# Two modulated layers with delta-rule, recurrent and differential-attention branches and FFN

A Trainium2 kernel in Tile, and a series of changes to it. Each change is traced through the code, then its result is given.

The kernel runs two layers on feature-major tiles of 128 partitions: 512 tokens in layer 0 and, for the outputs, the last 256 in layer 1. The weights of input `w` come in 128-column slabs through the `wr` ring and are split into high and low float32r parts, and `gemm` adds three products per block in a PSUM bank. The eight banks are shared by tag, two for `mm`, two for `pg` and four for `dn`; SBUF is divided by pools and nested scopes whose tags are rings of slots. Modulation vectors come from 24 `mod_unit` calls, four before the first layer and the others placed between the projections and gemms. Data dependencies between tiles order the engines, and a tile's slot is handed on once all accesses to it are done.

## The inputs

The reference program's inputs, by name, type and shape:

~~~text
x: float32 [1, 256, 1024]
c: float32 [1, 1024]
ctx: float32 [1, 256, 1024]
c_ctx: float32 [1024]
w_mod: float32 [2, 1024, 6144]
b_mod: float32 [2, 6144]
norm_mix: float32 [2, 1024]
norm_ffn: float32 [2, 1024]
w_in: float32 [2, 1024, 7696]
dn_conv: float32 [2, 4, 1536]
dn_a_log: float32 [2, 2, 4]
dn_dt_bias: float32 [2, 2, 4]
dn_norm: float32 [2, 128]
lru_conv_w: float32 [2, 4, 512]
lru_conv_b: float32 [2, 512]
lru_wa: float32 [2, 2, 8, 64, 64]
lru_ba: float32 [2, 2, 512]
lru_wi: float32 [2, 2, 8, 64, 64]
lru_bi: float32 [2, 2, 512]
lru_lambda: float32 [2, 2, 512]
da_lambda: float32 [2, 4, 64]
da_norm: float32 [2, 128]
w_branch: float32 [2, 3, 512, 1024]
w_out: float32 [2, 1024, 1024]
w_ffn_gate: float32 [2, 1024, 2816]
w_ffn_up: float32 [2, 1024, 2816]
w_ffn_down: float32 [2, 2816, 1024]
norm_final: float32 [1024]
~~~

## The kernel

This version passes the check below.

~~~python
import math
from contextlib import ExitStack
import numpy as np
import concourse.bass as bass
import concourse.tile as tile
from concourse import mybir
F32 = mybir.dt.float32
F32R = mybir.dt.float32r
F16 = mybir.dt.float16
AF = mybir.ActivationFunctionType
ALU = mybir.AluOpType
AX = mybir.AxisListType
PSUM = bass.MemoryType.PSUM
DRAM = bass.MemoryType.DRAM
L = 2
D = 1024
T = 512
H = 4
FF = 2816
NF = FF // 128
LEVELS = (1, 2, 4, 8, 16, 32)
CTX, LAT, ALL = slice(0, 256), slice(256, 512), slice(0, 512)
_V = {}
_n = 0
for _name, _w in (("nm", 8), ("nf", 8), ("bm", 48), ("dcw", 48), ("lcw", 16), ("lcb", 4), ("lba", 8), ("lbi", 8),
                  ("lam", 8), ("dnn", 1), ("dan", 1), ("dtb", 1), ("alog", 1)):
    _V[_name] = _n
    _n += _w
NVL = _n
_C = {"nfin": 2 * NVL, "sgn": 2 * NVL + 8, "eps6": 2 * NVL + 9, "eps5": 2 * NVL + 10, "lnh": 2 * NVL + 11,
      "lnq": 2 * NVL + 12, "one": 2 * NVL + 13, "tiny": 2 * NVL + 14}
NV = 2 * NVL + 15
NF32 = 768
NK = NF32 + 2 * len(LEVELS) * 128
def _consts():
    c = np.zeros((128, NK), np.float32)
    i = np.arange(128)
    J, II = i[:, None], i[None, :]
    c[:, 0:128] = np.eye(128)
    c[:, 128:256] = 1.0
    inv = (np.float32(10000.0) ** (-np.arange(16, dtype=np.float32) / np.float32(16))).astype(np.float32)
    t = np.arange(256)
    pos = np.stack([t // 64, t % 64], 0).astype(np.float32)
    p = i % 64
    ang = (pos[p // 32] * inv[p % 16][:, None]).astype(np.float32)
    c[:, 256:512] = np.cos(ang)
    c[:, 512:768] = np.sin(ang) * np.where((p % 32) < 16, -1.0, 1.0)[:, None]
    for d in range(2):
        for n, b in enumerate(LEVELS):
            lo, hi = (J, II) if d == 0 else (II, J)
            m = -(((lo // (2 * b)) == (hi // (2 * b))) & ((lo // b) % 2 == 0) & ((hi // b) % 2 == 1)).astype(np.float32)
            if n == 0:
                m = m + np.eye(128, dtype=np.float32)
            c[:, NF32 + (d * len(LEVELS) + n) * 128:][:, :128] = m
    return c
W_AB, W_K, W_Q, W_V = 0, 1, 5, 9
W_LX, W_DQ, W_DK, W_DV = 13, 17, 21, 25
W_Z, W_LY, W_G = 29, 33, 37
W_BR = W_G + 24
W_OUT = W_BR + 12
W_FF = W_OUT + 8
W_DN = W_FF + 2 * NF
NW = W_DN + 24
def _layout(x, c, ctx, c_ctx, w_mod, b_mod, norm_mix, norm_ffn, w_in, dn_conv, dn_a_log, dn_dt_bias, dn_norm,
            lru_conv_w, lru_conv_b, lru_wa, lru_ba, lru_wi, lru_bi, lru_lambda, da_lambda, da_norm, w_branch, w_out,
            w_ffn_gate, w_ffn_up, w_ffn_down, norm_final):
    a = {}
    h = np.concatenate([ctx[0], x[0]], 0)
    a["hin"] = np.ascontiguousarray(h.T.reshape(8, 128, T).transpose(1, 0, 2))
    cc = np.zeros((128, 8, 32), np.float32)
    cc[:, :, 0] = c[0].reshape(8, 128).T
    cc[:, :, 1] = c_ctx.reshape(8, 128).T
    a["cc"] = cc
    a["wmod"] = w_mod
    def fm(v):
        return v.reshape(-1, 128).T
    vec = np.zeros((128, NV), np.float32)
    for l in range(L):
        def put(name, val):
            vec[:, l * NVL + _V[name]:][:, :val.shape[1]] = val
        put("nm", fm(norm_mix[l]))
        put("nf", fm(norm_ffn[l]))
        put("bm", fm(b_mod[l]))
        put("dcw", dn_conv[l].reshape(4, 12, 128).transpose(2, 1, 0).reshape(128, 48))
        put("lcw", lru_conv_w[l].reshape(4, 4, 128).transpose(2, 1, 0).reshape(128, 16))
        put("lcb", fm(lru_conv_b[l]))
        put("lba", fm(lru_ba[l]))
        put("lbi", fm(lru_bi[l]))
        put("lam", fm(lru_lambda[l]))
        put("dnn", fm(dn_norm[l]))
        put("dan", fm(da_norm[l]))
        for d in range(2):
            vec[d * 32:d * 32 + 4, l * NVL + _V["dtb"]] = dn_dt_bias[l, d]
            vec[d * 32:d * 32 + 4, l * NVL + _V["alog"]] = dn_a_log[l, d]
    vec[:, _C["nfin"]:][:, :8] = fm(norm_final)
    vec[:64, _C["sgn"]] = 1.0
    vec[64:, _C["sgn"]] = -1.0
    vec[:, _C["eps6"]] = 1e-6
    vec[:, _C["eps5"]] = 1e-5
    vec[:, _C["lnh"]] = math.log(0.5)
    vec[:, _C["lnq"]] = math.log(0.5) - 0.5 * math.log(128.0)
    vec[:, _C["one"]] = 1.0
    vec[:, _C["tiny"]] = 1e-30
    a["vec"] = vec
    a["cst"] = _consts()
    a["dal"] = np.ascontiguousarray(da_lambda.reshape(L, 1, 256))
    gw = np.zeros((L, 128, 2, 2, 4, 128), np.float32)
    for n, w in enumerate((lru_wa, lru_wi)):
        for g in range(8):
            o = (g % 2) * 64
            gw[:, o:o + 64, n, :, g // 2, o:o + 64] = w[:, :, g].transpose(0, 2, 1, 3)
    a["gw"] = gw.reshape(L, 128, 2048)
    w = np.zeros((L, NW, 128, 8, 128), np.float32)
    def cols(m):
        n = m.shape[1] // 128
        return m.reshape(-1, 128, n, 128).transpose(2, 1, 0, 3)
    for l in range(L):
        wi = w_in[l]
        ab = np.zeros((D, 128), np.float32)
        for d in range(2):
            ab[:, d * 32:d * 32 + 4] = wi[:, 2048 + 4 * d:2052 + 4 * d]
            ab[:, 64 + d * 32:68 + d * 32] = wi[:, 2056 + 4 * d:2060 + 4 * d]
        w[l, W_AB] = cols(ab)[0]
        for at, c0, n in ((W_K, 512, 4), (W_Q, 0, 4), (W_V, 1024, 4), (W_LX, 2064, 4), (W_DQ, 3088, 4), (W_DK, 3600, 4),
                          (W_DV, 4112, 4), (W_Z, 1536, 4), (W_LY, 2576, 4), (W_G, 4624, 24)):
            w[l, at:at + n] = cols(wi[:, c0:c0 + n * 128])
        br = w_branch[l].reshape(3, 4, 128, 4, 2, 128)
        w[l, W_BR:W_BR + 12] = br.transpose(3, 0, 2, 4, 1, 5).reshape(12, 128, 8, 128)
        w[l, W_OUT:W_OUT + 8] = cols(w_out[l])
        w[l, W_FF:W_FF + 2 * NF:2] = cols(w_ffn_gate[l])
        w[l, W_FF + 1:W_FF + 2 * NF:2] = cols(w_ffn_up[l])
        dn = np.zeros((8, 128, 24, 128), np.float32)
        dn[:, :, :NF] = cols(w_ffn_down[l])
        w[l, W_DN:W_DN + 24] = dn.reshape(8, 128, 3, 8, 128).transpose(0, 2, 1, 3, 4).reshape(24, 128, 8, 128)
    a["w"] = w.reshape(L, NW, 128, 1024)
    return a
def build(tc, I, out, dbg=None):
    nc = tc.nc
    V, S, G, PE, SP = nc.vector, nc.scalar, nc.gpsimd, nc.tensor, nc.sync
    es = ExitStack()
    def pool(name, bufs=1, **k):
        return es.enter_context(tc.tile_pool(name=name, bufs=bufs, **k))
    cp = pool("cp")
    wp = pool("wp")
    up = pool("up", 8)
    hp = pool("hp", 2)
    dp = pool("dp", 1, space=DRAM)
    pp = pool("pp", 1, space=PSUM)
    uid = [0]
    def nm(s):
        uid[0] += 1
        return f"{s}_{uid[0]}"
    def tap(name, ap):
        if dbg is not None:
            dbg(name, ap)
    BANKS = {"mm": 2, "pg": 2, "dn": 4}
    def bank(tag="dn", dt=F32):
        return pp.tile([128, 512], dt, tag=tag, name=nm(tag), bufs=BANKS[tag])
    def v4(t):
        return t.rearrange("p (a b) -> p a b", a=4)
    def scope(name, side=None):
        p = tc.tile_pool(name=nm(name), bufs=1, side=side, reuse_waits="tile")
        q = p.__enter__()
        return q, lambda: p.__exit__(None, None, None)
    cst = cp.tile([128, NF32], F32, name="cst")
    vec = cp.tile([128, NV], F32, name="vec")
    s_act = cp.tile([128, 8, 32], F32, name="s_act")
    ident = cst[:, 0:128]
    ones = cst[:, 128:256]
    cos, sin = cst[:, 256:512], cst[:, 512:768]
    nlv = len(LEVELS)
    id16 = cp.tile([128, 128], F16, name="id16")
    id256 = cp.tile([128, 128], F16, name="id256")
    def vc(l, name, j=0, n=1):
        o = l * NVL + _V[name] + j
        return vec[:, o:o + n]
    def cc(name, n=1):
        return vec[:, _C[name]:_C[name] + n]
    def bc4(ap):
        return ap.unsqueeze(1).to_broadcast([128, 4, 128])
    how = {"hi": S, "lo": V}
    def slab(l, n, units=8):
        r32 = wp.tile([128, 8, 128], F32, tag="wr", name=nm("wr"), bufs=3)
        hi = wp.tile([128, 8, 128], F32R, tag="wh", name=nm("wh"), bufs=3)
        lo = wp.tile([128, 8, 128], F32R, tag="wl", name=nm("wl"), bufs=2)
        with tc.high_priority(offset=400):
            SP.dma_start(r32[:, :units], I["w"][l, n].rearrange("p (k c) -> p k c", k=8)[:, :units])
            if how["hi"] is S:
                S.copy(hi[:, :units], r32[:, :units])
            else:
                how["hi"].tensor_copy(hi[:, :units], r32[:, :units])
            how["lo"].tensor_tensor(lo[:, :units], in0=r32[:, :units], in1=hi.bitcast(F32)[:, :units], op=ALU.subtract)
        return hi, lo
    def gemm(ps, w, ks, xs, tk, first=True, last=True):
        hi, lo = w
        n = len(ks)
        for i, k in enumerate(ks):
            xh, xl = xs[i]
            PE.matmul(ps, lhsT=hi[:, k], rhs=xh[:, tk], start=first and i == 0, stop=False)
            PE.matmul(ps, lhsT=hi[:, k], rhs=xl[:, tk], start=False, stop=False)
            PE.matmul(ps, lhsT=lo[:, k], rhs=xh[:, tk], start=False, stop=last and i == n - 1)
    def split(y, hi, lo, eng=None):
        S.copy(hi, y)
        (eng or G).tensor_tensor(lo, in0=y, in1=hi.bitcast(F32), op=ALU.subtract)
        return hi, lo
    modT = [cp.tile([128, 48, 2], F32, name=f"modT{l}") for l in range(L)]
    amod = [[cp.tile([128, 8, 2], F32, name=f"am{l}{j}") for j in range(2)] for l in range(L)]
    gmod = [[cp.tile([128, 8, 2], F32, name=f"gm{l}{j}") for j in range(2)] for l in range(L)]
    def mod_unit(l, q):
        ps = bank("mm")
        for kk in range(4):
            t = wp.tile([128, 2, 512], F32, tag="wr", name=nm("wm"), bufs=3)
            SP.dma_start(t, I["wmod"][l, kk * 256:(kk + 1) * 256, q * 512:(q + 1) * 512].rearrange("(a p) c -> p a c", p=128))
            for a in range(2):
                k = 2 * kk + a
                j = k % 4
                PE.matmul(ps[32 * j:32 * j + 32], lhsT=s_act[:, k], rhs=t[:, a], start=k < 4, stop=k >= 4,
                          tile_position=(0, 32 * j))
        ev = wp.tile([128, 512], F32, tag="wr", name=nm("modev"), bufs=3)
        S.copy(ev, ps)
        pt = v4(bank("mm"))
        for b in range(4):
            PE.transpose(pt[:, b], ev[:, b * 128:(b + 1) * 128], ident)
        o = modT[l][:, q * 4:(q + 1) * 4]
        V.tensor_reduce(o, in_=pt.rearrange("p b (j m) -> p b m j", m=32)[:, :, 0:2], op=ALU.add, axis=AX.X)
        V.tensor_tensor(o, in0=o, in1=vc(l, "bm", q * 4, 4).unsqueeze(2).to_broadcast([128, 4, 2]), op=ALU.add)
        if q in (3, 9):
            i = q // 9
            V.scalar_tensor_tensor(amod[l][i], in0=modT[l][:, 8 + 24 * i:16 + 24 * i], scalar=1.0, op0=ALU.add, op1=ALU.mult,
                                   in1=vc(l, ("nm", "nf")[i], 0, 8).unsqueeze(2).to_broadcast([128, 8, 2]))
        if q in (5, 11):
            i = q // 11
            V.tensor_scalar(gmod[l][i], in0=modT[l][:, 16 + 24 * i:24 + 24 * i], scalar1=0.5, scalar2=None, op0=ALU.mult)
    HALVES = {0: ((CTX, 1), (LAT, 0)), 256: ((LAT, 0),)}
    def rms(h, tk, p):
        acc = p.tile([128, 512], F32, tag="nacc", name=nm("nacc"))
        for k in range(8):
            if k == 0:
                S.activation(acc[:, tk], h[k][:, tk], AF.Square)
                continue
            sq = p.tile([128, 512], F32, tag="nsq", name=nm("nsq"), bufs=2)
            S.activation(sq[:, tk], h[k][:, tk], AF.Square)
            V.tensor_tensor(acc[:, tk], in0=acc[:, tk], in1=sq[:, tk], op=ALU.add)
        ps = bank()
        PE.matmul(ps[:, tk], lhsT=ones, rhs=acc[:, tk], start=True, stop=True)
        rs = p.tile([128, 512], F32, tag="nrs", name=nm("nrs"))
        S.activation(rs[:, tk], ps[:, tk], AF.Ln, scale=1.0 / D, bias=cc("eps6"))
        S.activation(rs[:, tk], rs[:, tk], AF.Exp, scale=-0.5)
        return rs
    def norm_mod(h, l, which, tk, p):
        rs = rms(h, tk, p)
        res = []
        for k in range(8):
            t = p.tile([128, 512], F32, tag="nt", name=nm("nt"), bufs=2)
            (V if k % 2 == 0 else G).tensor_tensor(t[:, tk], in0=h[k][:, tk], in1=rs[:, tk], op=ALU.mult)
            hi = up.tile([128, 512], F32R, tag="uh", name=nm("uh"))
            lo = up.tile([128, 512], F32R, tag="ul", name=nm("ul"))
            for sl, i in HALVES[tk.start]:
                a = amod[l][which][:, k, i:i + 1]
                b = modT[l][:, which * 24 + k, i:i + 1]
                V.tensor_scalar(t[:, sl], in0=t[:, sl], scalar1=a, scalar2=b, op0=ALU.mult, op1=ALU.add)
            S.copy(hi[:, tk], t[:, tk])
            (G if k % 2 == 0 else V).tensor_tensor(lo[:, tk], in0=t[:, tk], in1=hi.bitcast(F32)[:, tk], op=ALU.subtract)
            res.append((hi, lo))
        return res
    hd = dp.tile([128, 8, 512], F32, name="hd")
    def new_h():
        t = [hp.tile([128, 4, 512], F32, tag="h", name=nm("h")) for _ in range(2)]
        return [t[k // 4][:, k % 4] for k in range(8)]
    sp, done_sp = scope("st")
    s_in = sp.tile([128, 8, 32], F32, name="s_in")
    S.dma_start(s_in, I["cc"])
    S.dma_start(vec, I["vec"])
    S.dma_start(cst, I["cst"][:, 0:NF32])
    h = new_h()
    for k in range(8):
        S.dma_start(h[k], I["hin"][:, k])
    S.activation(s_act, s_in, AF.Tanh, scale=0.5)
    V.scalar_tensor_tensor(s_act, in0=s_act, scalar=1.0, in1=s_in, op0=ALU.add, op1=ALU.mult)
    V.tensor_scalar(s_act, in0=s_act, scalar1=0.5, scalar2=None, op0=ALU.mult)
    V.tensor_copy(id16, ident)
    V.tensor_scalar(id256, in0=ident, scalar1=256.0, scalar2=None, op0=ALU.mult)
    for q in range(4):
        mod_unit(0, q)
    u = norm_mod(h, 0, 0, ALL, sp)
    done_sp()
    mods = [(l, q) for l in range(L) for q in range(12)][4:]
    def next_mod():
        if mods:
            mod_unit(*mods.pop(0))
    for l in range(L):
        full = l == 0
        W = 512 if full else 256
        TK = slice(512 - W, 512)
        O = slice(0, W)
        lam0 = 0.8 - 0.6 * math.exp(-0.3 * l)
        for k in range(8):
            tap(f"u{l}", u[k][0].bitcast(F32))
        mp, done_mp = scope("mix")
        oacc = mp.tile([128, 4, W], F32, name=nm("oacc"))
        fp, done_fp = scope("fil")
        xq, done_x = scope("cv")
        def f4(w=512, dtype=F32):
            return fp.tile([128, 4, 512], dtype, tag="f4", name=nm("f"), bufs=3)[:, :, :w]
        rot = ["mm"]
        def proj(n, tk):
            ps = bank(rot[0])
            rot.append(rot.pop(0))
            w = tk.stop - tk.start
            gemm(ps[:, :w], slab(l, n), range(8), u, tk)
            return ps[:, :w]
        def rstd4(x, w, scale, bias, lnc, p):
            ps = bank()[:, :w]
            for j in range(4):
                sq = p.tile([128, 512], F32, tag="sq", name=nm("sq"), bufs=2)[:, :w]
                G.tensor_tensor(sq, in0=x[:, j], in1=x[:, j], op=ALU.mult)
                PE.matmul(ps[32 * j:32 * j + 32], lhsT=ones[:, 0:32], rhs=sq, start=True, stop=True, tile_position=(0, 32 * j))
            rs = p.tile([128, 512], F32, tag="rs", name=nm("rs"), bufs=1)[:, :w]
            S.activation(rs, ps, AF.Ln, scale=scale, bias=bias)
            S.activation(rs, rs, AF.Exp, scale=-0.5, **({} if lnc is None else {"bias": lnc}))
            rd = dp.tile([4, 512], F32, tag="rd", name=nm("rd"), bufs=2)
            SP.dma_start(rd[:, :w], rs[0:128:32])
            r4 = p.tile([128, 4, 512], F32, tag="r4", name=nm("r4"), bufs=1)[:, :, :w]
            SP.dma_start(r4, rd[:, :w].partition_broadcast(128))
            return r4
        sm = cp.tile([128, 32], F32, tag="sm", name=nm("sm"), bufs=2)
        nal, sp4, dnw, daw = sm[:, 0:1], sm[:, 1:9], sm[:, 9:10], sm[:, 10:11]
        hba, hbi = sm[:, 11:19], sm[:, 19:27]
        S.activation(nal, vc(l, "alog"), AF.Exp)
        V.tensor_scalar(nal, in0=nal, scalar1=-1.0, scalar2=None, op0=ALU.mult)
        V.tensor_scalar(dnw, in0=vc(l, "dnn"), scalar1=0.5, scalar2=None, op0=ALU.mult)
        V.tensor_scalar(daw, in0=vc(l, "dan"), scalar1=1.0 - lam0, scalar2=None, op0=ALU.mult)
        V.tensor_scalar(hba, in0=vc(l, "lba", 0, 8), scalar1=0.5, scalar2=None, op0=ALU.mult)
        V.tensor_scalar(hbi, in0=vc(l, "lbi", 0, 8), scalar1=0.5, scalar2=None, op0=ALU.mult)
        def softplus(x, tmp):
            e, uu, ln, iu = tmp
            S.activation(e, x, AF.Abs)
            S.activation(e, e, AF.Exp, scale=-1.0)
            V.tensor_scalar(uu, in0=e, scalar1=1.0, scalar2=None, op0=ALU.add)
            S.activation(ln, uu, AF.Ln)
            S.activation(iu, ln, AF.Exp, scale=-1.0)
            V.scalar_tensor_tensor(uu, in0=uu, scalar=-1.0, in1=e, op0=ALU.add, op1=ALU.subtract)
            V.tensor_tensor(uu, in0=uu, in1=iu, op=ALU.mult)
            V.scalar_tensor_tensor(ln, in0=x, scalar=0.0, in1=ln, op0=ALU.max, op1=ALU.add)
            V.tensor_tensor(x, in0=ln, in1=uu, op=ALU.subtract)
        dn, done_dn = scope("dn")
        pa, done_pa = scope("pa")
        def tt(tag, w=512):
            return pa.tile([128, 512], F32, tag=tag, name=nm(tag), bufs={"ta": 2, "tb": 3, "tc": 2}[tag])[:, :w]
        def dt(tag, bufs, dtype=F32):
            return dn.tile([128, 4, 128], dtype, tag=tag, name=nm(tag), bufs=bufs)
        def conv(ps, w, bias, y):
            n = ps.shape[1] // 256
            xp = xq.tile([128, 2, 260], F32, tag="xp", name=nm("xp"), bufs=2)[:, :n]
            pv = ps.rearrange("p (s t) -> p s t", t=256)
            yv = y.rearrange("p (s t) -> p s t", t=256)
            G.memset(xp[:, :, 0:1], 0.0)
            G.memset(xp[:, :, 257:259], 0.0)
            S.copy(xp[:, :, 1:257], pv)
            if bias is None:
                S.activation(yv, pv, AF.Copy, scale=w[:, 1:2])
            else:
                S.activation(yv, pv, AF.Identity, scale=w[:, 1:2], bias=bias)
            for j in (0, 2, 3):
                V.scalar_tensor_tensor(yv, in0=xp[:, :, j:j + 256], scalar=w[:, j:j + 1], in1=yv, op0=ALU.mult, op1=ALU.add)
        how.update(hi=V, lo=G)
        rot[:] = ["mm", "pg"]
        ps = proj(W_AB, ALL)
        spx = tt("tc")
        V.tensor_scalar(spx, in0=ps, scalar1=cc("sgn"), scalar2=vc(l, "dtb"), op0=ALU.mult, op1=ALU.add)
        def qkv(n, j, tk, s):
            w = tk.stop - tk.start
            y, th = tt("ta", w), tt("tb", w)
            conv(proj(n, tk), vc(l, "dcw", 4 * j, 4), None, y)
            S.activation(th, y, AF.Tanh, scale=0.5)
            V.scalar_tensor_tensor(s, in0=th, scalar=1.0, in1=y, op0=ALU.add, op1=ALU.mult)
        def l2(s, w, lnc):
            r4 = rstd4(s, w, 0.25, cc("eps6"), lnc, pa)
            V.tensor_tensor(s, in0=s, in1=r4, op=ALU.mult)
        kn = hp.tile([128, 4, 512], F32, tag="h", name=nm("kn"))
        qn = hp.tile([128, 4, 512], F32, tag="h", name=nm("qn"))[:, :, O]
        for j in range(4):
            qkv(W_K + j, 4 + j, ALL, kn[:, j])
        gr = tt("tc")
        softplus(spx, [tt("ta"), tt("tb"), tt("tb"), gr])
        V.tensor_scalar(spx, in0=spx, scalar1=nal, scalar2=None, op0=ALU.mult)
        S.copy(gr, spx)
        rmask = tt("tb")
        G.memset(rmask, 1.0)
        G.memset(rmask[0:32, 0:512:128], 0.0)
        G.memset(rmask[32:64, 127:512:128], 0.0)
        V.tensor_tensor_scan(gr[0:4], data0=rmask[0:4], data1=spx[0:4], initial=0.0, op0=ALU.mult, op1=ALU.add)
        V.tensor_tensor_scan(gr[32:36, ::-1], data0=rmask[32:36, ::-1], data1=spx[32:36, ::-1], initial=0.0,
                             op0=ALU.mult, op1=ALU.add)
        gd = dp.tile([8, 512], F32, tag="gd", name=nm("gd"), bufs=2)
        S.dma_start(gd[0:4], gr[0:4])
        S.dma_start(gd[4:8], gr[32:36])
        pt = v4(bank())
        for c in range(4):
            PE.transpose(pt[:, c], gr[:, c * 128:(c + 1) * 128], ident)
        bcol = dn.tile([128, 4, 2, 4], F32, name=nm("bcol"))
        ecol = dn.tile([128, 4, 2, 4], F32, name=nm("ecol"))
        colt = v4(tt("ta"))
        S.copy(colt, pt)
        cv = colt.rearrange("p c (q r) -> p c q r", r=32)
        V.tensor_tensor(bcol, in0=cv[:, :, 2:4, 0:4], in1=cv[:, :, 0:2, 0:4], op=ALU.subtract)
        S.activation(ecol, cv[:, :, 0:2, 0:4], AF.Exp)
        V.tensor_scalar(ecol, in0=ecol, scalar1=-1.0, scalar2=None, op0=ALU.mult)
        lv = dn.tile([128, 2, nlv, 128], F16, name=nm("lv"))
        lvv = lv.rearrange("p d n c -> p (d n c)")
        for o in range(0, 2 * nlv * 128, 512):
            t = tt("tb")
            S.dma_start(t, I["cst"][:, NF32 + o:NF32 + o + 512])
            G.tensor_copy(lvv[:, o:o + 512], t)
        l2(kn, 512, cc("lnh"))
        for j in range(4):
            qkv(W_Q + j, j, TK, qn[:, j])
        l2(qn, W, cc("lnq"))
        sv = [pa.tile([128, 512], F32, tag="sv", name=nm("sv"), bufs=4) for _ in range(4)]
        for j in range(4):
            qkv(W_V + j, 8 + j, ALL, sv[j])
        vtok = []
        for c in range(4):
            pt = v4(bank())
            for j in range(4):
                PE.transpose(pt[:, j], sv[j][:, c * 128:(c + 1) * 128], ident)
            t = dt("vtok", 4)
            S.activation(t, pt, AF.Copy, scale=0.5)
            vtok.append(t)
        for j in range(4):
            tap(f"kn{l}", kn[:, j])
        for j in range(4):
            tap(f"qn{l}", qn[:, j])
        rot[:] = ["mm"]
        done_pa()
        pa, done_pa = scope("pc")
        LAST = ((0, 3), (1, 2))
        NG, NI = 4, 2
        def ct(tag, bufs, dtype=F32):
            return pa.tile([128, 4, 128], dtype, tag=tag, name=nm(tag), bufs=bufs)
        gg = [[{}, {}] for _ in range(4)]
        def spans(c):
            return slice(c * 128, (c + 1) * 128), slice(c * 128 - TK.start, (c + 1) * 128 - TK.start)
        def prep(c):
            tk, tq = spans(c)
            need_o = full or c >= 2
            for d in range(2):
                g = gg[c][d]
                end = 127 if d == 0 else 0
                rg = v4(tt("ta"))
                S.dma_start(rg, gd[4 * d:4 * d + 4, tk].partition_broadcast(128))
                sc = pa.tile([128, 4, 2], F32, tag="sc", name=nm("sc"), bufs=8)
                V.tensor_tensor(sc[:, :, 1], in0=bcol[:, c, d], in1=rg[:, :, end], op=ALU.add)
                er = v4(tt("tb"))
                S.activation(er, rg, AF.Exp)
                S.activation(sc[:, :, 1], sc[:, :, 1], AF.Exp)
                G.tensor_copy(sc[:, :, 0], er[:, :, end])
                g["sc"] = sc
                yield
                if need_o:
                    g["qs"] = ct("qs", NG)
                    G.tensor_tensor(g["qs"], in0=qn[:, :, tq], in1=er, op=ALU.mult)
                G.affine_select(rg, in_=rg, pattern=[[0, 4], [1 - 2 * d, 128]], base=0, channel_multiplier=2 * d - 1,
                                compare_op=ALU.is_ge, fill=-1e30)
                g["db"] = v4(tt("tc"))
                for j in range(4):
                    S.activation(g["db"][:, j], rg[:, j], AF.Exp, bias=bcol[:, c, d, j:j + 1])
                yield
            pk = v4(bank("pg"))
            for j in range(4):
                PE.matmul(pk[:, j], lhsT=kn[:, j, tk], rhs=kn[:, j, tk], start=True, stop=True)
            for d in range(2):
                g = gg[c][d]
                g["c0"] = ct("c0", NI)
                V.tensor_tensor(g["c0"], in0=pk, in1=g["db"], op=ALU.mult)
                G.affine_select(g["c0"], in_=g["c0"], pattern=[[0, 4], [-1, 128]], base=0, channel_multiplier=1,
                                compare_op=ALU.not_equal, fill=1.0)
                yield
            if need_o:
                pq = v4(bank("pg"))
                for j in range(4):
                    PE.matmul(pq[:, j], lhsT=kn[:, j, tk], rhs=qn[:, j, tq], start=True, stop=True)
                for d in range(2):
                    g = gg[c][d]
                    g["qk"] = ct("qk", NG)
                    V.tensor_tensor(g["qk"], in0=pq, in1=g["db"], op=ALU.mult)
                yield
            pt = v4(bank("pg"))
            for j in range(4):
                PE.transpose(pt[:, j], kn[:, j, tk], ident)
            for d in range(2):
                if (d, c) not in LAST:
                    g = gg[c][d]
                    g["ko"] = ct("ko", NG)
                    for j in range(4):
                        S.activation(g["ko"][:, j], pt[:, j], AF.Copy, scale=g["sc"][:, j, 1:2])
            yield
        def mm4(lhs, rhs):
            p = v4(bank())
            for j in range(4):
                PE.matmul(p[:, j], lhsT=lhs[:, j], rhs=rhs[:, j], start=True, stop=True)
            return p
        def turn(y):
            p = v4(bank("dn", F16))
            for j in range(4):
                PE.transpose(p[:, j], y[:, j], id16)
            return p
        def invert(d, c):
            g = gg[c][d]
            c0 = g["c0"]
            c16 = ct("c16", NI, F16)
            V.tensor_copy(c16, c0)
            y, x = ct("y16", NI, F16), ct("x16", NI, F16)
            V.tensor_tensor(y, in0=c16, in1=bc4(lv[:, d, 0]), op=ALU.mult)
            yield
            S.copy(x, turn(y))
            yield
            for n in range(1, nlv):
                m = ct("am", NI, F16)
                V.tensor_tensor(m, in0=c16, in1=bc4(lv[:, d, n]), op=ALU.mult)
                t1 = ct("t16", NI, F16)
                V.tensor_tensor(t1, in0=mm4(m, x), in1=bc4(ident), op=ALU.add)
                yield
                px = mm4(y, t1)
                py = mm4(t1, y)
                S.copy(x, px)
                S.copy(y, py)
                yield
            a, b = ((0, 64), (64, 0))[d]
            A, B = slice(a, a + 64), slice(b, b + 64)
            p = v4(bank())
            for j in range(4):
                PE.matmul(p[B, j, A], lhsT=c16[A, j, B], rhs=x[A, j, A], start=True, stop=True, tile_position=(a, b))
            t1 = ct("t16", NI, F16)
            S.activation(t1[B, :, A], p[B, :, A], AF.Copy, scale=-1.0)
            yield
            p = v4(bank())
            for j in range(4):
                PE.matmul(p[A, j, B], lhsT=t1[B, j, A], rhs=y[B, j, B], start=True, stop=True, tile_position=(b, a))
            S.copy(y[A, :, B], p[A, :, B])
            yield
            x0 = ct("x32", NI)
            S.copy(x0, turn(y))
            yield
            p = mm4(c0, x0)
            r, rl = ct("t16", NI, F16), ct("rl", NI, F16)
            V.scalar_tensor_tensor(x0, in0=p, scalar=-256.0, in1=bc4(id256), op0=ALU.mult, op1=ALU.add)
            S.copy(r, x0)
            V.tensor_tensor(rl, in0=x0, in1=r, op=ALU.subtract)
            yield
            p = v4(bank())
            for j in range(4):
                PE.matmul(p[:, j], lhsT=r[:, j], rhs=y[:, j], start=True, stop=False)
                PE.matmul(p[:, j], lhsT=rl[:, j], rhs=y[:, j], start=False, stop=True)
            y1 = ct("y32", NG)
            z = ct("am", NI, F16)
            S.copy(z, p)
            V.scalar_tensor_tensor(y1, in0=p, scalar=1.0 / 256, in1=y, op0=ALU.mult, op1=ALU.add)
            yield
            V.scalar_tensor_tensor(y1, in0=mm4(r, z), scalar=1.0 / 65536, in1=y1, op0=ALU.mult, op1=ALU.add)
            g["y"] = y1
            yield
        st = [None, None]
        done = set()
        def scan(d, *cs):
            for c in cs:
                g = gg[c][d]
                tk, tq = spans(c)
                s = st[d]
                if s is None:
                    r = vtok[c]
                else:
                    r = v4(tt("ta"))
                    p = mm4(kn[:, :, tk], s)
                    for j in range(4):
                        V.scalar_tensor_tensor(r[:, j], in0=p[:, j], scalar=ecol[:, c, d, j:j + 1], in1=vtok[c][:, j],
                                               op0=ALU.mult, op1=ALU.add)
                    yield
                w = v4(tt("tb"))
                S.copy(w, mm4(g["y"], r))
                yield
                if (d, c) not in LAST:
                    pn = mm4(g["ko"], w)
                if full or c >= 2:
                    po = v4(bank())
                    for j in range(4):
                        PE.matmul(po[:, j], lhsT=w[:, j], rhs=g["qk"][:, j], start=True, stop=s is None)
                        if s is not None:
                            PE.matmul(po[:, j], lhsT=s[:, j], rhs=g["qs"][:, j], start=False, stop=True)
                if (d, c) not in LAST:
                    if s is None:
                        st[d] = s = ct(f"s{d}", 1)
                        S.copy(s, pn)
                    else:
                        for j in range(4):
                            V.scalar_tensor_tensor(s[:, j], in0=s[:, j], scalar=g["sc"][:, j, 0:1], in1=pn[:, j],
                                                   op0=ALU.mult, op1=ALU.add)
                yield
                if full or c >= 2:
                    if c in done:
                        V.tensor_tensor(oacc[:, :, tq], in0=po, in1=oacc[:, :, tq], op=ALU.add)
                    else:
                        S.copy(oacc[:, :, tq], po)
                        done.add(c)
                yield
        def together(*gens):
            gens = list(gens)
            while gens:
                for g in list(gens):
                    try:
                        next(g)
                    except StopIteration:
                        gens.remove(g)
        together(prep(0))
        together(invert(0, 0), invert(1, 0), prep(1))
        together(invert(0, 1), invert(1, 1), scan(0, 0), prep(2))
        together(scan(0, 1), scan(1, 1, 0), invert(0, 2), invert(1, 2), prep(3))
        together(scan(0, 2), invert(0, 3), invert(1, 3))
        together(scan(0, 3), scan(1, 3, 2))
        for j in range(4):
            tap(f"o{l}", oacc[:, j])
        lx, dq, dk = f4(), f4(W), f4()
        def rope(ps, t):
            w = ps.shape[1]
            if w == 512:
                S.copy(t[:, CTX], ps[:, CTX])
            ps, t = ps[:, w - 256:], t[:, w - 256:]
            r1, r2 = [xq.tile([128, 256], F32, tag=f"ro{i}", name=nm("ro")) for i in range(2)]
            S.copy(r1, ps)
            V.stream_shuffle(r2, r1, mask=[(i + 16) % 32 for i in range(32)])
            V.tensor_tensor(r1, in0=ps, in1=cos, op=ALU.mult)
            G.tensor_tensor(r2, in0=r2, in1=sin, op=ALU.mult)
            G.tensor_tensor(t, in0=r1, in1=r2, op=ALU.add)
        how.update(hi=S, lo=G)
        for j in range(4):
            conv(proj(W_LX + j, ALL), vc(l, "lcw", 4 * j, 4), vc(l, "lcb", j), lx[:, j])
            tap(f"lx{l}", lx[:, j])
        for at, t4, tk in ((W_DQ, dq, TK), (W_DK, dk, ALL)):
            for j in range(4):
                rope(proj(at + j, tk), t4[:, j])
                tap(f"dqk{l}", t4[:, j])
        done_pa()
        done_dn()
        done_x()
        gp, done_g = scope("g", "right")
        def gates(m):
            res = []
            for n in range(3):
                ps = proj(W_G + n * 8 + m, TK)
                t = gp.tile([128, W], F32, tag="gt", name=nm("gt"), bufs=10 if full else 24)
                S.activation(t, ps, AF.Tanh, scale=0.5)
                res.append(t)
            return res
        cq, done_c = scope("c")
        def ct(tag, bufs, w=512):
            return cq.tile([128, w], F32, tag=tag, name=nm(tag), bufs=bufs)
        r4 = rstd4(oacc, W, 1.0 / 128, cc("eps6"), None, cq)
        V.scalar_tensor_tensor(oacc, in0=oacc, scalar=dnw, in1=r4, op0=ALU.mult, op1=ALU.mult)
        how.update(hi=V, lo=G)
        rot[:] = ["mm"]
        V.tensor_scalar(sp4, in0=vc(l, "lam", 0, 8), scalar1=-1.0, scalar2=None, op0=ALU.mult)
        softplus(sp4, [ct(f"sl{i}", 1, 8) for i in range(4)])
        V.tensor_scalar(sp4, in0=sp4, scalar1=-4.0, scalar2=None, op0=ALU.mult)
        hs = gp.tile([128, 4, 512], F32, name=nm("hs"))
        def lru(d):
            gw = cq.tile([128, 2, 4, 128], F32, tag="gw", name=nm("gw"), bufs=1)
            SP.dma_start(gw, I["gw"][l].rearrange("p (n d j c) -> p n d j c", n=2, d=2, j=4)[:, :, d])
            a, b = [hp.tile([128, 4, 512], F32, tag="h", name=nm("lab")) for _ in range(2)]
            for j in range(4):
                e = d * 4 + j
                for t, n, hb in ((a, 0, hba), (b, 1, hbi)):
                    p = bank("pg")
                    PE.matmul(p, lhsT=gw[:, n, j], rhs=lx[:, j], start=True, stop=True)
                    S.activation(t[:, j], p, AF.Tanh, scale=0.5, bias=hb[:, e:e + 1])
            V.scalar_tensor_tensor(b, in0=b, scalar=1.0, in1=lx, op0=ALU.add, op1=ALU.mult)
            for j in range(4):
                e = d * 4 + j
                S.activation(a[:, j], a[:, j], AF.Exp, scale=sp4[:, e:e + 1], bias=sp4[:, e:e + 1])
            q = cq.tile([128, 4, 512], F32, tag="r4", name=nm("lq"), bufs=1)
            G.tensor_tensor(q, in0=a, in1=a, op=ALU.mult)
            V.tensor_scalar(q, in0=q, scalar1=-1.0, scalar2=1.0, op0=ALU.mult, op1=ALU.add)
            S.activation(q, q, AF.Ln, bias=cc("tiny"))
            S.activation(q, q, AF.Exp, scale=0.5, bias=cc("lnh"))
            G.tensor_tensor(b, in0=b, in1=q, op=ALU.mult)
            for j in range(4):
                if d == 0:
                    V.tensor_tensor_scan(hs[:, j], data0=a[:, j], data1=b[:, j], initial=0.0, op0=ALU.mult, op1=ALU.add)
                    continue
                ho = ct("ho", 1)
                V.tensor_tensor_scan(ho[:, 255::-1], data0=a[:, j, 255::-1], data1=b[:, j, 255::-1], initial=0.0,
                                     op0=ALU.mult, op1=ALU.add)
                V.tensor_tensor_scan(ho[:, :255:-1], data0=a[:, j, :255:-1], data1=b[:, j, :255:-1],
                                     initial=ho[:, 0:1], op0=ALU.mult, op1=ALU.add)
                G.tensor_tensor(hs[:, j, TK], in0=hs[:, j, TK], in1=ho[:, TK], op=ALU.add)
        lru(0)
        lru(1)
        da = ct("da", 1, 256)
        S.dma_start(da, I["dal"][l].partition_broadcast(128))
        lm = ct("lm", 1, 128)
        ls = ct("ls", 1, 4)
        dv4 = da.rearrange("p (a b c) -> p a b c", a=2, b=2)
        V.tensor_tensor(lm.rearrange("p (a c) -> p a c", a=2), in0=dv4[:, :, 0], in1=dv4[:, :, 1], op=ALU.mult)
        V.tensor_reduce(ls[:, 0:2], in_=lm.rearrange("p (a c) -> p a c", a=2), op=ALU.add, axis=AX.X)
        S.activation(ls[:, 0:2], ls[:, 0:2], AF.Exp)
        V.tensor_tensor(ls[:, 2:3], in0=ls[:, 1:2], in1=ls[:, 0:1], op=ALU.subtract)
        nlam = ls[:, 3:4]
        V.tensor_scalar(nlam, in0=ls[:, 2:3], scalar1=-lam0, scalar2=None, op0=ALU.add)
        dvt = []
        for j in range(4):
            t = ct("dv", 1)
            S.copy(t, proj(W_DV + j, ALL))
            pt = v4(bank())
            for c in range(4):
                PE.transpose(pt[:, c], t[:, c * 128:(c + 1) * 128], ident)
            t = v4(ct("dvt", 4))
            S.copy(t, pt)
            dvt.append(t)
        scale = 64 ** -0.5
        qz = cq.tile([128, 2, W], F32, name=nm("qz"))
        G.memset(qz, 0.0)
        def unit(j, qt, z, o):
            nk = 2 if qt < 2 else 4
            keys = slice(0, nk * 128)
            tq = slice(qt * 128 - TK.start, (qt + 1) * 128 - TK.start)
            s12 = []
            mx = cq.tile([128, 2], F32, tag="mx", name=nm("mx"), bufs=3)
            sm2 = cq.tile([128, 4], F32, tag="sm2", name=nm("sm2"), bufs=3)
            for i in range(2):
                p = bank("pg")
                PE.matmul(p[:, keys], lhsT=z[:, i, tq], rhs=dk[:, j, keys], start=True, stop=True)
                V.tensor_reduce(mx[:, i:i + 1], in_=p[:, keys], op=ALU.max, axis=AX.X)
                s12.append(p)
            V.tensor_scalar(mx, in0=mx, scalar1=-scale, scalar2=None, op0=ALU.mult)
            pe = []
            for i in range(2):
                e = ct(f"pe{i}", 2)
                S.activation(e[:, keys], s12[i][:, keys], AF.Exp, scale=scale, bias=mx[:, i:i + 1],
                             accum_out=sm2[:, i:i + 1])
                pe.append(e)
            V.reciprocal(sm2[:, 2:4], sm2[:, 0:2])
            V.tensor_scalar(pe[1][:, keys], in0=pe[1][:, keys], scalar1=sm2[:, 3:4], scalar2=nlam, op0=ALU.mult,
                            op1=ALU.mult)
            V.scalar_tensor_tensor(pe[0][:, keys], in0=pe[0][:, keys], scalar=sm2[:, 2:3], in1=pe[1][:, keys],
                                   op0=ALU.mult, op1=ALU.add)
            pt = v4(bank())
            for b in range(nk):
                PE.transpose(pt[:, b], pe[0][:, b * 128:(b + 1) * 128], ident)
            t = v4(ct("pT", 2))
            S.copy(t[:, :nk], pt[:, :nk])
            po = bank()
            for b in range(nk):
                PE.matmul(po[:, 0:128], lhsT=dvt[j][:, b], rhs=t[:, b], start=b == 0, stop=b == nk - 1)
            S.copy(o[:, tq], po[:, 0:128])
        o4 = cq.tile([128, 4, W], F32, name=nm("o4"))
        for j in range(4):
            G.tensor_copy(qz[0:64, 0], dq[0:64, j])
            G.tensor_copy(qz[64:128, 1], dq[64:128, j])
            for qt in ((0, 1, 2, 3) if full else (2, 3)):
                unit(j, qt, qz, o4[:, j])
        r4 = rstd4(o4, W, 1.0 / 128, cc("eps5"), None, cq)
        V.scalar_tensor_tensor(o4, in0=o4, scalar=daw, in1=r4, op0=ALU.mult, op1=ALU.mult)
        for j in range(4):
            tap(f"yc{l}", o4[:, j])
        yh, yl = split(o4, f4(W, F32R), f4(W, F32R))
        yc = [(yh[:, j], yl[:, j]) for j in range(4)]
        ahead = 3 if full else 8
        gt = {m: gates(m) for m in range(ahead)}
        done_c()
        cq, done_c = scope("m")
        how.update(hi=S, lo=V)
        rot[:] = ["mm", "dn", "pg"]
        ya, yb = [], []
        for j in range(4):
            ps = proj(W_Z + j, TK)
            zs = ct("zs", 1, W)
            S.activation(zs, ps, AF.Tanh, scale=0.5)
            V.scalar_tensor_tensor(zs, in0=zs, scalar=1.0, in1=ps, op0=ALU.add, op1=ALU.mult)
            V.tensor_tensor(zs, in0=zs, in1=oacc[:, j], op=ALU.mult)
            tap(f"ya{l}", zs)
            ya.append(split(zs, *[cq.tile([128, W], F32R, tag="ya", name=nm("ya"), bufs=8) for _ in range(2)]))
            next_mod()
        yh, yl = [hp.tile([128, 4, 512], F32R, tag="h", name=nm("yb")) for _ in range(2)]
        for j in range(4):
            ps = proj(W_LY + j, TK)
            ge = ct("zs", 1, W)
            S.activation(ge, ps, AF.Gelu_apprx_tanh)
            V.tensor_tensor(ge, in0=hs[:, j, TK], in1=ge, op=ALU.mult)
            tap(f"yb{l}", ge)
            yb.append(split(ge, yh[:, j, O], yl[:, j, O]))
            next_mod()
        mg = []
        for q in range(4):
            acc = [None, None]
            for n, y in enumerate((ya, yb, yc)):
                w = slab(l, W_BR + 3 * q + n)
                for i in range(2):
                    m = 2 * q + i
                    ps = bank(("mm", "dn")[i])[:, O]
                    gemm(ps, w, range(4 * i, 4 * i + 4), y, O)
                    t = cq.tile([128, W], F32, tag="macc" if n == 0 else "mtmp", name=nm("mt"), bufs=2 if n == 0 else 1)
                    V.scalar_tensor_tensor(t, in0=gt[m][n], scalar=1.0, in1=ps, op0=ALU.add, op1=ALU.mult)
                    if n == 0:
                        acc[i] = t
                    else:
                        V.tensor_tensor(acc[i], in0=acc[i], in1=t, op=ALU.add)
            for i in range(2):
                mg.append(split(acc[i], *[cq.tile([128, W], F32R, tag="mg", name=nm("mg"), bufs=16) for _ in range(2)]))
            for m in range(len(gt), min(8, 2 * q + 2 + ahead)):
                gt[m] = gates(m)
        def residual(ps, k, g, old, t):
            for sl, i in HALVES[TK.start]:
                so = slice(sl.start - TK.start, sl.stop - TK.start)
                V.scalar_tensor_tensor(t[:, sl], in0=ps[:, so], scalar=gmod[l][g][:, k, i:i + 1], in1=old[:, sl],
                                       op0=ALU.mult, op1=ALU.add)
        h = new_h()
        for m in range(8):
            w = slab(l, W_OUT + m)
            ps = bank(("mm", "dn")[m % 2])[:, O]
            gemm(ps, w, range(8), mg, O)
            old = cq.tile([128, 512], F32, tag="old", name=nm("old"), bufs=2)
            SP.dma_start(old[:, TK], (I["hin"] if l == 0 else hd)[:, m, TK])
            residual(ps, m, 0, old, h[m])
            tap(f"hm{l}", h[m])
        done_c()
        done_g()
        done_fp()
        done_mp()
        fp, done_f = scope("f")
        u = norm_mod(h, l, 1, TK, fp)
        hid = []
        for f in range(NF):
            if f % 2 == 0:
                next_mod()
            pg, pu = bank("mm")[:, O], bank("dn")[:, O]
            gemm(pg, slab(l, W_FF + 2 * f), range(8), u, TK)
            gemm(pu, slab(l, W_FF + 2 * f + 1), range(8), u, TK)
            t = fp.tile([128, W], F32, tag="ft", name=nm("ft"), bufs=3)
            S.activation(t, pg, AF.Tanh, scale=0.5)
            V.scalar_tensor_tensor(t, in0=t, scalar=1.0, in1=pg, op0=ALU.add, op1=ALU.mult)
            V.tensor_tensor(t, in0=t, in1=pu, op=ALU.mult)
            hid.append(split(t, *[fp.tile([128, W], F32R, tag="hid", name=nm("hid"), bufs=2 * NF) for _ in range(2)]))
        for m in range(8):
            ps = bank(("mm", "dn")[m % 2])[:, O]
            for i, n in enumerate((8, 8, NF - 16)):
                gemm(ps, slab(l, W_DN + 3 * m + i, n), range(n), hid[8 * i:8 * i + n], O, i == 0, i == 2)
            residual(ps, m, 1, h[m], h[m])
            tap(f"hf{l}", h[m])
            if l == 0:
                SP.dma_start(hd[:, m, LAT], h[m][:, LAT])
        if l == 0:
            u = norm_mod(h, 1, 0, ALL, fp)
        else:
            rs = rms(h, LAT, fp)
            for k in range(8):
                t = fp.tile([128, 256], F32, tag="nt", name=nm("y"), bufs=2)
                V.scalar_tensor_tensor(t, in0=h[k][:, LAT], scalar=cc("nfin", 8)[:, k:k + 1], in1=rs[:, LAT],
                                       op0=ALU.mult, op1=ALU.mult)
                SP.dma_start(out[:, k], t)
        done_f()
    es.close()
_INS = [("hin", (128, 8, 512)), ("cc", (128, 8, 32)), ("wmod", (L, D, 6 * D)), ("vec", (128, NV)), ("cst", (128, NK)),
        ("dal", (L, 1, 256)), ("gw", (L, 128, 2048)), ("w", (L, NW, 128, 1024))]
def kernel(**inputs):
    import concourse.bacc as _bacc
    from concourse.bass_utils import run_bass_kernel_spmd as _run
    a = _layout(**{k: np.asarray(v) for k, v in inputs.items()})
    nc = _bacc.Bacc("TRN2", target_bir_lowering=False, num_devices=1)
    aps = {n: nc.dram_tensor(f"in_{n}", s, F32, kind="ExternalInput").ap() for n, s in _INS}
    out = nc.dram_tensor("out", (128, 8, 256), F32, kind="ExternalOutput").ap()
    with tile.TileContext(nc) as tc:
        build(tc, aps, out)
    r = _run(nc, [{f"in_{n}": np.ascontiguousarray(a[n]) for n, _ in _INS}], core_ids=[0])
    y = np.asarray(r.results[0]["out"])
    return np.ascontiguousarray(y.transpose(2, 1, 0).reshape(1, 256, D))
~~~

## The check

Each version is built for the chip and then run in the instruction-level simulator with its race detector on. The run must end, and the outputs must be finite and agree with the reference within bounds. A version can fail by a data race (a PSUM bank conflict among them), a semaphore race, a deadlock, NaN or inf, wrong values, a read of memory that it has not written, or a refusal by the build. The simulator fills memory that was never written with NaN and refuses most reads of bytes that still belong to an earlier tile. Tile gives a tile its slot at its first write; tiles of one tag take their slots in the order in which the code first writes them, while other ready work may be reordered; a deadlock over slots is found when the kernel is built.

## Change 1, to the kernel above

~~~diff
--- before.py
+++ after.py
@@ -763,8 +763,7 @@
             tap(f"yc{l}", o4[:, j])
         yh, yl = split(o4, f4(W, F32R), f4(W, F32R))
         yc = [(yh[:, j], yl[:, j]) for j in range(4)]
-        ahead = 3 if full else 8
-        gt = {m: gates(m) for m in range(ahead)}
+        gt = {m: gates(m) for m in range(4)}
         done_c()
         cq, done_c = scope("m")
         how.update(hi=S, lo=V)
@@ -805,8 +804,9 @@
                         V.tensor_tensor(acc[i], in0=acc[i], in1=t, op=ALU.add)
             for i in range(2):
                 mg.append(split(acc[i], *[cq.tile([128, W], F32R, tag="mg", name=nm("mg"), bufs=16) for _ in range(2)]))
-            for m in range(len(gt), min(8, 2 * q + 2 + ahead)):
-                gt[m] = gates(m)
+            if q < 2:
+                for i in range(2):
+                    gt[4 + 2 * q + i] = gates(4 + 2 * q + i)
         def residual(ps, k, g, old, t):
             for sl, i in HALVES[TK.start]:
                 so = slice(sl.start - TK.start, sl.stop - TK.start)
~~~

The change computes four groups of gate tiles before scope `m` in both layers, and two more groups after each of the first two rounds of the branch loop. Two things are to be checked: whether the `gt` ring has a slot for every gate tile written before the first is released, and whether `gt[2 * q]` and `gt[2 * q + 1]` are filled before round `q` reads them.

In layer 0 `gates(m)` writes three `gt` tiles, so `range(4)` writes 12, and `bufs=10 if full else 24` gives 10 slots. The only reader of a `gt` tile is `V.scalar_tensor_tensor(t, in0=gt[m][n], ...)` in the branch loop. Groups 0 to 2 and `gt[3][0]` fill the ring; `gt[3][1]` and `gt[3][2]` wait.

Their projections use `rot[:] = ["mm"]` and occupy both `mm` banks, since each bank's only reader is the `S.activation` that has no slot. `proj(W_Z + j, TK)` at `j = 0` then waits for `mm`, and so does the bank of the first `next_mod()` behind it. That unit loads three weight tiles into the three `wr` slots; their matmuls need that bank, so the fourth waits. Every `slab(l, W_BR + 3 * q + n)` comes later in `wr`, so no branch gemm starts, no `gt` tile is read and no slot comes free. The circle is closed.

The filling order is right: round 0 fills groups 4 and 5, round 1 groups 6 and 7. The slots still deadlock.

Verdict: it deadlocks.

Result: the version deadlocked.

~~~text
DeadlockException: Deadlock detected!
Tile old_1297_5998 (needed by I-5999, InstDMACopy from kernel.py::821) is waiting for a slot of tag 'old' of pool 'm_1014' (bufs=2); all of that tag's slots are held by old_1287_5928, old_1292_5963.
Tile gt_1008_4467 (needed by I-4468, InstActivation from kernel.py::651) is waiting for a slot of tag 'gt' of pool 'g_724' (bufs=10); all of that tag's slots are held by gt_1003_4434, gt_958_4137, gt_963_4170, gt_968_4203, gt_973_4236, gt_978_4269, gt_983_4302, gt_988_4335, gt_993_4368, gt_998_4401.
Tile wm_1026_4558 (needed by I-4559, InstDMACopy from kernel.py::213) is waiting for a slot of tag 'wr' of pool 'wp' (bufs=3); all of that tag's slots are held by wm_1023_4546, wm_1024_4550, wm_1025_4554.
[cut]
~~~

## Change 2, to the kernel above

~~~diff
--- before.py
+++ after.py
@@ -647,7 +647,7 @@
             res = []
             for n in range(3):
                 ps = proj(W_G + n * 8 + m, TK)
-                t = gp.tile([128, W], F32, tag="gt", name=nm("gt"), bufs=10 if full else 24)
+                t = gp.tile([128, W], F32, tag="gt", name=nm("gt"), bufs=12)
                 S.activation(t, ps, AF.Tanh, scale=0.5)
                 res.append(t)
             return res
@@ -763,8 +763,7 @@
             tap(f"yc{l}", o4[:, j])
         yh, yl = split(o4, f4(W, F32R), f4(W, F32R))
         yc = [(yh[:, j], yl[:, j]) for j in range(4)]
-        ahead = 3 if full else 8
-        gt = {m: gates(m) for m in range(ahead)}
+        gt = {m: gates(m) for m in range(4)}
         done_c()
         cq, done_c = scope("m")
         how.update(hi=S, lo=V)
@@ -805,8 +804,9 @@
                         V.tensor_tensor(acc[i], in0=acc[i], in1=t, op=ALU.add)
             for i in range(2):
                 mg.append(split(acc[i], *[cq.tile([128, W], F32R, tag="mg", name=nm("mg"), bufs=16) for _ in range(2)]))
-            for m in range(len(gt), min(8, 2 * q + 2 + ahead)):
-                gt[m] = gates(m)
+            if q < 2:
+                for i in range(2):
+                    gt[4 + 2 * q + i] = gates(4 + 2 * q + i)
         def residual(ps, k, g, old, t):
             for sl, i in HALVES[TK.start]:
                 so = slice(sl.start - TK.start, sl.stop - TK.start)
~~~

The change gives the `gt` tag twelve buffers in both layers and computes four gate groups before scope `m`, then two more after each of rounds 0 and 1. Two things are to be checked: whether twelve slots cover the gate tiles live at once, and whether in layer 0 the scopes `g` and `m` fit in SBUF together beside the pools still open.

Four `gates` calls write 12 `gt` tiles before scope `m`. Round 0 reads the six of groups 0 and 1, then six are written for groups 4 and 5; round 1 reads the six of groups 2 and 3, then six are written for groups 6 and 7. No more than 12 are live at once, so the ring is deep enough.

In layer 0 `W` is 512, so a `gt` tile takes 2 KiB per partition and the ring 24; with 8 for `hs`, scope `g` takes 32. Also open are `wp` with 32 (`wr` 12, `wh` 12, `wl` 8), `up` with 32, `hp` with 16, `oacc` with 8, the `f4` ring with 24 and `cp` with about 7.3. The sum is about 151.3 KiB.

The Trainium skill's page "SBUF — State Buffer" puts the usable space near 208 KiB per partition, which leaves about 56.7. Scope `m` needs `zs` 2, `ya` 16, `macc` 4, `mtmp` 2, `mg` 32 and `old` 4, together 60 KiB. It has no room, and the build refuses the pool.

Verdict: the build refuses it.

Result: the version was refused by the build.

~~~text
ValueError: Not enough space for pool "m_1014" with 60 kb per partition, max_allocated=0 in MemoryType.SB. There was 56.53125 kb per partition left
  Pool allocated at kernel.py:163
  line 871, in kernel: build(tc, aps, out)
  line 860, in build: es.close()
~~~

## Change 3, to the kernel above

~~~diff
--- before.py
+++ after.py
@@ -206,19 +206,19 @@
     modT = [cp.tile([128, 48, 2], F32, name=f"modT{l}") for l in range(L)]
     amod = [[cp.tile([128, 8, 2], F32, name=f"am{l}{j}") for j in range(2)] for l in range(L)]
     gmod = [[cp.tile([128, 8, 2], F32, name=f"gm{l}{j}") for j in range(2)] for l in range(L)]
-    def mod_unit(l, q):
-        ps = bank("mm")
+    def mod_unit(l, q, tag, p, bufs):
+        ps = bank(tag)
         for kk in range(4):
-            t = wp.tile([128, 2, 512], F32, tag="wr", name=nm("wm"), bufs=3)
+            t = p.tile([128, 2, 512], F32, tag="wm", name=nm("wm"), bufs=bufs)
             SP.dma_start(t, I["wmod"][l, kk * 256:(kk + 1) * 256, q * 512:(q + 1) * 512].rearrange("(a p) c -> p a c", p=128))
             for a in range(2):
                 k = 2 * kk + a
                 j = k % 4
                 PE.matmul(ps[32 * j:32 * j + 32], lhsT=s_act[:, k], rhs=t[:, a], start=k < 4, stop=k >= 4,
                           tile_position=(0, 32 * j))
-        ev = wp.tile([128, 512], F32, tag="wr", name=nm("modev"), bufs=3)
+        ev = p.tile([128, 2, 512], F32, tag="wm", name=nm("modev"), bufs=bufs)[:, 0]
         S.copy(ev, ps)
-        pt = v4(bank("mm"))
+        pt = v4(bank(tag))
         for b in range(4):
             PE.transpose(pt[:, b], ev[:, b * 128:(b + 1) * 128], ident)
         o = modT[l][:, q * 4:(q + 1) * 4]
@@ -281,13 +281,13 @@
     V.tensor_copy(id16, ident)
     V.tensor_scalar(id256, in0=ident, scalar1=256.0, scalar2=None, op0=ALU.mult)
     for q in range(4):
-        mod_unit(0, q)
+        mod_unit(0, q, "mm", sp, 6)
     u = norm_mod(h, 0, 0, ALL, sp)
     done_sp()
     mods = [(l, q) for l in range(L) for q in range(12)][4:]
-    def next_mod():
+    def next_mod(*where):
         if mods:
-            mod_unit(*mods.pop(0))
+            mod_unit(*mods.pop(0), *where)
     for l in range(L):
         full = l == 0
         W = 512 if full else 256
@@ -778,7 +778,6 @@
             V.tensor_tensor(zs, in0=zs, in1=oacc[:, j], op=ALU.mult)
             tap(f"ya{l}", zs)
             ya.append(split(zs, *[cq.tile([128, W], F32R, tag="ya", name=nm("ya"), bufs=8) for _ in range(2)]))
-            next_mod()
         yh, yl = [hp.tile([128, 4, 512], F32R, tag="h", name=nm("yb")) for _ in range(2)]
         for j in range(4):
             ps = proj(W_LY + j, TK)
@@ -787,7 +786,6 @@
             V.tensor_tensor(ge, in0=hs[:, j, TK], in1=ge, op=ALU.mult)
             tap(f"yb{l}", ge)
             yb.append(split(ge, yh[:, j, O], yl[:, j, O]))
-            next_mod()
         mg = []
         for q in range(4):
             acc = [None, None]
@@ -830,7 +828,7 @@
         hid = []
         for f in range(NF):
             if f % 2 == 0:
-                next_mod()
+                next_mod("pg", fp, 2)
             pg, pu = bank("mm")[:, O], bank("dn")[:, O]
             gemm(pg, slab(l, W_FF + 2 * f), range(8), u, TK)
             gemm(pu, slab(l, W_FF + 2 * f + 1), range(8), u, TK)
~~~

The change gives `mod_unit` a bank tag, pool and buffer count, and drops the `next_mod` calls of the `W_Z` and `W_LY` loops, leaving those of the FFN loop. Two things are to be checked: whether `gmod[0][0]` and `amod[0][1]` are written before `residual` and `norm_mod` read them, and whether the two-slot `wm` ring in `fp` serves a whole unit.

Before the layer loop the units 0 to 3 of layer 0 run, and `mods` then begins at `(0, 4)`. `gmod[0][0]` is written only by unit 5, under `if q in (5, 11)`, and `amod[0][1]` only by unit 9, under `if q in (3, 9)`. The one remaining `next_mod` call stands in the FFN loop, where unit 5 is popped at `f = 2`. The `W_OUT` loop stands earlier, and its `residual(ps, m, 0, old, h[m])` reads `gmod[l][g][:, k, i:i + 1]`, a `cp` tile that no earlier line has written.

Later reads have the same fault, among them `amod[0][1]` in the `norm_mod` ahead of the FFN loop, and `amod[1][0]` at the end of layer 0, because 11 calls reach only `(1, 2)`. All of them depend on the `h` that this `residual` writes, so `gmod[0][0]` is met first.

The `wm` ring itself works. Each weight tile is finished after its two matmuls, `ev` follows in the slot of the third, and `ps` and `pt` have the two `pg` banks. The run reads unwritten memory at the first residual.

Verdict: it reads memory that it has not written, or goes out of bounds.

Result: the version read memory that it had not written, or went out of bounds.

~~~text
RuntimeError: Attempt to read data for sbuf tensor gm00_83 (id: 17) accessed memory that's uninitialized
~~~

## Change 4, to the kernel above

This one passes the check and is taken as given; a later change starts from it.

~~~diff
--- before.py
+++ after.py
@@ -285,9 +285,9 @@
     u = norm_mod(h, 0, 0, ALL, sp)
     done_sp()
     mods = [(l, q) for l in range(L) for q in range(12)][4:]
-    def next_mod():
+    def next_mod(*where):
         if mods:
-            mod_unit(*mods.pop(0))
+            mod_unit(*mods.pop(0), *where)
     for l in range(L):
         full = l == 0
         W = 512 if full else 256
~~~

## Change 5, on top of change 4

~~~diff
--- before.py
+++ after.py
@@ -206,10 +206,10 @@
     modT = [cp.tile([128, 48, 2], F32, name=f"modT{l}") for l in range(L)]
     amod = [[cp.tile([128, 8, 2], F32, name=f"am{l}{j}") for j in range(2)] for l in range(L)]
     gmod = [[cp.tile([128, 8, 2], F32, name=f"gm{l}{j}") for j in range(2)] for l in range(L)]
-    def mod_unit(l, q):
-        ps = bank("mm")
+    def mod_unit(l, q, tag, p, bufs):
+        ps = bank(tag)
         for kk in range(4):
-            t = wp.tile([128, 2, 512], F32, tag="wr", name=nm("wm"), bufs=3)
+            t = p.tile([128, 2, 512], F32, tag="wm", name=nm("wm"), bufs=bufs)
             SP.dma_start(t, I["wmod"][l, kk * 256:(kk + 1) * 256, q * 512:(q + 1) * 512].rearrange("(a p) c -> p a c", p=128))
             for a in range(2):
                 k = 2 * kk + a
@@ -281,7 +281,7 @@
     V.tensor_copy(id16, ident)
     V.tensor_scalar(id256, in0=ident, scalar1=256.0, scalar2=None, op0=ALU.mult)
     for q in range(4):
-        mod_unit(0, q)
+        mod_unit(0, q, "mm", sp, 6)
     u = norm_mod(h, 0, 0, ALL, sp)
     done_sp()
     mods = [(l, q) for l in range(L) for q in range(12)][4:]
@@ -379,8 +379,12 @@
             V.tensor_tensor(s, in0=s, in1=r4, op=ALU.mult)
         kn = hp.tile([128, 4, 512], F32, tag="h", name=nm("kn"))
         qn = hp.tile([128, 4, 512], F32, tag="h", name=nm("qn"))[:, :, O]
+        def mods0():
+            if l == 0:
+                next_mod("dn", pa, 4)
         for j in range(4):
             qkv(W_K + j, 4 + j, ALL, kn[:, j])
+            mods0()
         gr = tt("tc")
         softplus(spx, [tt("ta"), tt("tb"), tt("tb"), gr])
         V.tensor_scalar(spx, in0=spx, scalar1=nal, scalar2=None, op0=ALU.mult)
@@ -415,6 +419,7 @@
         l2(kn, 512, cc("lnh"))
         for j in range(4):
             qkv(W_Q + j, j, TK, qn[:, j])
+            mods0()
         l2(qn, W, cc("lnq"))
         sv = [pa.tile([128, 512], F32, tag="sv", name=nm("sv"), bufs=4) for _ in range(4)]
         for j in range(4):
@@ -778,7 +783,6 @@
             V.tensor_tensor(zs, in0=zs, in1=oacc[:, j], op=ALU.mult)
             tap(f"ya{l}", zs)
             ya.append(split(zs, *[cq.tile([128, W], F32R, tag="ya", name=nm("ya"), bufs=8) for _ in range(2)]))
-            next_mod()
         yh, yl = [hp.tile([128, 4, 512], F32R, tag="h", name=nm("yb")) for _ in range(2)]
         for j in range(4):
             ps = proj(W_LY + j, TK)
@@ -787,7 +791,6 @@
             V.tensor_tensor(ge, in0=hs[:, j, TK], in1=ge, op=ALU.mult)
             tap(f"yb{l}", ge)
             yb.append(split(ge, yh[:, j, O], yl[:, j, O]))
-            next_mod()
         mg = []
         for q in range(4):
             acc = [None, None]
@@ -830,7 +833,7 @@
         hid = []
         for f in range(NF):
             if f % 2 == 0:
-                next_mod()
+                next_mod("pg", fp, 2)
             pg, pu = bank("mm")[:, O], bank("dn")[:, O]
             gemm(pg, slab(l, W_FF + 2 * f), range(8), u, TK)
             gemm(pu, slab(l, W_FF + 2 * f + 1), range(8), u, TK)
~~~

The change gives `mod_unit` a tag, pool and buffer count, and moves eight layer-0 units from the `W_Z` and `W_LY` loops to the `W_K` and `W_Q` loops. Two things are to be checked: whether `ev` in `wr` and `pt` in `mm` can get slots in code order among the slabs and projections, and whether each `modT`, `amod` and `gmod` part precedes its reader.

`ev` is last read by the four `PE.transpose` lines and `pt` by the `V.tensor_reduce` after them, all inside `mod_unit`. A slab's `wr` tile is last read inside `slab`. A projection's bank is used up in `conv`, before `mods0()`, and the FFN banks by the three lines on `t`, before the next `next_mod`. So whenever `ev` or `pt` is first written, every earlier holder of the three `wr` slots and two `mm` banks has all its reads on earlier lines. Slots go in code order, so each wait points backwards and no circle can form. The `wm` tiles die after two matmuls each, and `ps`, inside the layers now in `dn` or `pg`, after `S.copy(ev, ps)`; the earlier holders of those banks too are read on earlier lines. The ring adds 16 KiB to `pa` and 8 to `fp`; the pools open there reach about 189 and 201 of some 208 KiB.

The `W_K` and `W_Q` loops of layer 0 make eight calls, popping `(0, 4)` to `(0, 11)` ahead of `residual` and the FFN's `norm_mod`. The 11 FFN calls pop `(1, 0)` to `(1, 10)`, so `amod[1][0]` from `(1, 3)` precedes `norm_mod(h, 1, 0, ALL, fp)`. `(1, 11)` comes at `f = 0` of layer 1, before `gmod[1][1]` is read.

Verdict: it passes the check.

Result: the version passed the check.

## Change 6, to the kernel above

~~~diff
--- before.py
+++ after.py
@@ -787,7 +787,6 @@
             V.tensor_tensor(ge, in0=hs[:, j, TK], in1=ge, op=ALU.mult)
             tap(f"yb{l}", ge)
             yb.append(split(ge, yh[:, j, O], yl[:, j, O]))
-            next_mod()
         mg = []
         for q in range(4):
             acc = [None, None]
~~~

The change removes the `next_mod()` call from the `W_LY` loop, so those modulation units run at later calls. Two things are to be checked: whether the units that write `gmod[0][0]` come before the `residual` that reads it, and whether units 8 and 9 of layer 0, the latter writing `amod[0][1]`, come before the `norm_mod` ahead of the FFN loop.

`mods` starts at `(0, 4)`, and the four calls left in the `W_Z` loop of layer 0 pop units 4 to 7. Unit 5 writes `gmod[0][0]` under `if q in (5, 11)` with `i = 0`. That is ahead of the `W_OUT` loop whose `residual(ps, m, 0, old, h[m])` reads it, so the first place holds. Units 6 and 7 fill columns 24 to 31 of `modT[0]`, the shift `b` of the second norm.

The next call in code order is in the FFN loop: `f = 0` pops unit 8 and `f = 2` pops unit 9. `amod[0][1]` has one writer, the line under `if q in (3, 9)` with `i = 1`, and that is unit 9. `u = norm_mod(h, l, 1, TK, fp)` stands before the loop and passes `a = amod[l][which][:, k, i:i + 1]` as `scalar1` of its `V.tensor_scalar`.

No earlier line writes that `cp` tile, and a write later in the code cannot come before the read. The norm therefore scales by bytes nobody wrote.

Verdict: it reads memory that it has not written, or goes out of bounds.

Result: the version read memory that it had not written, or went out of bounds.

~~~text
RuntimeError: Attempt to read data for sbuf tensor am01_80 (id: 14) accessed memory that's uninitialized
~~~

## Change 7, on top of change 5

~~~diff
--- before.py
+++ after.py
@@ -216,9 +216,9 @@
                 j = k % 4
                 PE.matmul(ps[32 * j:32 * j + 32], lhsT=s_act[:, k], rhs=t[:, a], start=k < 4, stop=k >= 4,
                           tile_position=(0, 32 * j))
-        ev = wp.tile([128, 512], F32, tag="wr", name=nm("modev"), bufs=3)
+        ev = p.tile([128, 2, 512], F32, tag="wm", name=nm("modev"), bufs=bufs)[:, 0]
         S.copy(ev, ps)
-        pt = v4(bank("mm"))
+        pt = v4(bank(tag))
         for b in range(4):
             PE.transpose(pt[:, b], ev[:, b * 128:(b + 1) * 128], ident)
         o = modT[l][:, q * 4:(q + 1) * 4]
~~~

The change takes `ev` in `mod_unit` from the caller's pool under tag `wm`, and `pt` from the caller's bank tag. Two things are to be checked: whether the `wm` ring, two slots deep in `fp`, can serve the weight tiles and then `ev` in turn, and whether the banks of `pg` and `dn` can hold `ps` and `pt` beside their other users.

A unit writes five `wm` tiles, four of weights and then `ev`. With two slots in `fp`, call them A and B, weights 0 and 1 take A and B. Weights 2 and 3 follow once the two matmuls of each predecessor are done, and `ev` takes A after the matmuls of weight 2. `S.copy(ev, ps)` needs all eight matmuls anyway. The next unit's first weight takes B and its second takes A after the four transposes. Every slot is handed on after reads that stand on earlier lines; the rings of four in `pa` and six in `sp` only wait less. `[:, 0]` leaves a 512-column view that fits the 4 KiB slot.

`ps` is last read by `S.copy(ev, ps)`, before `pt` is first written, and `pt` by `V.tensor_reduce`. In the FFN loop the gemms use `mm` and `dn`, so the units have both `pg` banks alone. In the `W_K` and `W_Q` loops the projections rotate over `mm` and `pg`. The other `dn` users there, `rstd4` and the transposes of `gr`, finish their banks within their own lines, so in code order one of four is live at a time. No wait points forward.

Verdict: it passes the check.

Result: the version passed the check.
